# A change to a kernel

A Trainium2 kernel in Tile. Each change is traced through the code before it is run; then its result is given, and at the end why.

## The inputs

From the reference program:

~~~python
D_MODEL = 1024
BATCH = 1
SEQ = 512
DEPTH = 1
N_HEADS = 8
HEAD_DIM = 64
ATTN_WIDTH = N_HEADS * HEAD_DIM
Q_BLOCK = 128
CONV_WIDTH = D_MODEL // 2
CONV_KERNEL = 31
N_EXPERTS = 32
TOP_K = 4
D_EXPERT = D_MODEL
SWIGLU_LIMIT = 7.0
SWIGLU_ALPHA = 1.702
MOE_BLOCK = 128
RMS_EPS = 1e-5
LN_EPS = 1e-5
N_MOD = 6
COL_SIZES = (CONV_WIDTH, CONV_WIDTH,
             ATTN_WIDTH, ATTN_WIDTH, ATTN_WIDTH,
             N_HEADS,
             D_MODEL, D_MODEL)
IN_COLS = sum(COL_SIZES)
kernel_name = "hybrid_conv_fox_moe_block"
_drawn_inputs = setup_inputs
def setup_inputs(seed: int = 0) -> dict:
    key = jax.random.key(seed)
    ks = jax.random.split(key, 24)
    f32 = jnp.float32
    L, D = DEPTH, D_MODEL
    def nrm(k, shape, fan_in, mult=1.0):
        return jax.random.normal(k, shape, f32) * (mult * fan_in ** -0.5)
    return {
        "x": jax.random.normal(ks[0], (BATCH, SEQ, D), f32),
        "c": jax.random.normal(ks[1], (BATCH, D), f32),
        "w_ada": nrm(ks[2], (L, D, N_MOD * D), D, 0.5),
        "b_ada": 0.02 * jax.random.normal(ks[3], (L, N_MOD * D), f32),
        "norm1_g": 1.0 + 0.05 * jax.random.normal(ks[4], (L, D), f32),
        "w_in": nrm(ks[5], (L, D, IN_COLS), D),
        "b_forget": jax.random.uniform(ks[6], (L, N_HEADS), f32, 1.0, 4.0),
        "conv_w": nrm(ks[7], (L, CONV_KERNEL, CONV_WIDTH), CONV_KERNEL),
        "conv_b": 0.02 * jax.random.normal(ks[8], (L, CONV_WIDTH), f32),
        "conv_ln_g": 1.0 + 0.05 * jax.random.normal(ks[9], (L, CONV_WIDTH), f32),
        "conv_ln_b": 0.02 * jax.random.normal(ks[10], (L, CONV_WIDTH), f32),
        "w_conv_out": nrm(ks[11], (L, CONV_WIDTH, D), CONV_WIDTH),
        "w_attn_out": nrm(ks[12], (L, ATTN_WIDTH, D), ATTN_WIDTH),
        "w_out": nrm(ks[13], (L, D, D), D),
        "norm2_g": 1.0 + 0.05 * jax.random.normal(ks[14], (L, D), f32),
        "w_router": nrm(ks[15], (L, D, N_EXPERTS), D),
        "b_router": 0.01 * jax.random.normal(ks[16], (L, N_EXPERTS), f32),
        "w_exp_in": nrm(ks[17], (L, N_EXPERTS, D, 2 * D_EXPERT), D),
        "b_exp_in": 0.02 * jax.random.normal(ks[18], (L, N_EXPERTS, 2 * D_EXPERT), f32),
        "w_exp_out": nrm(ks[19], (L, N_EXPERTS, D_EXPERT, D), D_EXPERT),
        "b_exp_out": 0.02 * jax.random.normal(ks[20], (L, N_EXPERTS, D), f32),
        "final_g": 1.0 + 0.05 * jax.random.normal(ks[21], (D,), f32),
    }
def setup_inputs(seed=0):
    import zlib
    import numpy as np
    out = dict(_drawn_inputs(seed))
    spreads = {}
    factors = {'norm1_g': 4.135,
     'conv_b': 6.753,
     'conv_ln_g': 5.32,
     'conv_ln_b': 23.459,
     'b_router': 14.196,
     'b_exp_in': 8.0,
     'b_exp_out': 24.911,
     'norm2_g': 3.296}
    for name, (base, spread) in spreads.items():
        noise = np.random.default_rng([zlib.crc32(name.encode()), seed]).standard_normal(out[name].shape)
        drawn = base * np.exp(spread * noise) if base else spread * noise
        out[name] = __import__('jax').numpy.asarray(drawn.astype(out[name].dtype))
    for name, factor in factors.items():
        out[name] = (out[name] * factor).astype(out[name].dtype)
    return out
~~~

## The kernel

This version passes the check below. Parts that the changes do not touch are left out, as marked.

~~~python
import math
from contextlib import ExitStack
import concourse.bass as bass
import concourse.tile as tile
from concourse import mybir
from concourse._compat import with_exitstack
F32 = mybir.dt.float32
F32R = mybir.dt.float32r
BF = mybir.dt.bfloat16
I32 = mybir.dt.int32
U32 = mybir.dt.uint32
AF = mybir.ActivationFunctionType
OP = mybir.AluOpType
AX = mybir.AxisListType
PSUM = bass.MemoryType.PSUM
DRAM = bass.MemoryType.DRAM
P = 128
T = 512
D = 1024
NB = T // P
KC = D // P
NH = 8
HD = 64
CW = 512
NTAP = 31
NE = 32
TOPK = 4
FE = 1024
LIMIT = 7.0
ALPHA = 1.702
EPS = 1e-5
FAR = 8192.0
LAST = 2
NW2 = 5
TOP = LIMIT / (1.0 + math.exp(-ALPHA * LIMIT))
@with_exitstack
def hybrid_block(ctx, tc, x, c, w_ada, b_ada, norm1_g, w_in, b_forget, conv_w, conv_b, conv_ln_g,
# ... lines 38 to 40 left out
    MM = nc.tensor.matmul
    TR = nc.tensor.transpose
    ACT = nc.scalar.activation
    TT = nc.vector.tensor_tensor
    TS = nc.vector.tensor_scalar
    STT = nc.vector.scalar_tensor_tensor
# ... lines 47 to 51 left out
    K = ctx.enter_context(tc.tile_pool(name="const", bufs=1))
    W = ctx.enter_context(tc.tile_pool(name="wring", bufs=3))
    G = ctx.enter_context(tc.tile_pool(name="group", bufs=3))
    DR = ctx.enter_context(tc.tile_pool(name="scratch", bufs=1, space=DRAM))
    h2d = DR.tile([T, D], F32, name="h2d")
    x1d = DR.tile([T, D], F32, name="x1d")
    yd = DR.tile([T * TOPK, D], F32, name="yd")
    modd = DR.tile([4, D], F32, name="modd")
    def bc(src, n, parts=P):
        return bass.AP(tensor=src.tensor, offset=src.offset, ap=[[0, parts], [1, n]])
    def f32(ap):
        return ap.bitcast(F32)
    jp = K.tile([P, P], I32, name="jp")
    nc.gpsimd.iota(jp, pattern=[[1, P]], base=0, channel_multiplier=-1)
    ident = K.tile([P, P], F32, name="ident")
    TS(ident, jp, 0.0, None, op0=OP.is_equal)
    identb = K.tile([P, P], BF, name="identb")
    TS(identb, jp, 0.0, None, op0=OP.is_equal)
    strict = K.tile([P, P], BF, name="strict")
    TS(strict, jp, 0.0, None, op0=OP.is_gt)
    onesb = K.tile([P, P], BF, name="onesb")
    nc.vector.memset(onesb, 1.0)
    ones = K.tile([P, P], F32, name="ones")
    nc.vector.memset(ones, 1.0)
    slots = K.tile([P, P], BF, name="slots")
    nc.gpsimd.iota(slots, pattern=[[1, P]], base=1, channel_multiplier=0,
                   allow_small_or_imprecise_dtypes=True)
    eiota = K.tile([P, NE], F32, name="eiota")
    nc.gpsimd.iota(eiota, pattern=[[1, NE]], base=0, channel_multiplier=0,
                   allow_small_or_imprecise_dtypes=True)
    pcol = K.tile([P, 1], F32, name="pcol")
    nc.gpsimd.iota(pcol, pattern=[[0, 1]], base=0, channel_multiplier=1,
                   allow_small_or_imprecise_dtypes=True)
    pcol4 = K.tile([P, 1], F32, name="pcol4")
    TS(pcol4, pcol, 4.0, None, op0=OP.mult)
    info = K.tile([P, NB, NE, 6], BF, name="info")
# ... lines 88 to 90 left out
    kiota = K.tile([P, TOPK], F32, name="kiota")
    nc.gpsimd.iota(kiota, pattern=[[1, TOPK]], base=0, channel_multiplier=0,
                   allow_small_or_imprecise_dtypes=True)
    def rsqrt(dst, src, scale, pool, **kw):
        shape = list(dst.shape)
        v = pool.tile(shape, F32, name="rs_v", **(kw or {"bufs": 1}))
        t = pool.tile(shape, F32, name="rs_t", **(kw or {"bufs": 1}))
        TS(v, src, scale, EPS, op0=OP.mult, op1=OP.add)
        ACT(dst, v, AF.Sqrt)
        nc.vector.reciprocal(dst, dst)
        TT(t, dst, dst, op=OP.mult)
        STT(t, v, -0.5, t, op0=OP.mult, op1=OP.mult)
        STT(dst, t, 1.5, dst, op0=OP.add, op1=OP.mult)
    posb = K.tile([P, NB, NE], BF, name="posb")
    Gd = K.tile([P, NB, NE], F32, name="Gd")
    Mb = K.tile([P, NB, NE], BF, name="Mb")
    posf = K.tile([P, NB, NE], F32, name="posf")
    cnt = K.tile([P, NE], F32, name="cnt")
    v8 = K.tile([P, NB, 8], F32, name="v8")
    i8 = K.tile([P, NB, 8], U32, name="i8")
    tok0 = K.tile([P, 2], I32, name="tok0")
    mosti = K.tile([1, 1], I32, name="mosti")
    slot_tiles = {}
    AD = []
# ... lines 115 to 117 left out
    CG = 2568
    CA = CG + D
    COL = {"uv": 0, "ug": 512, "q": 1024, "k": 1536, "v": 2048, "gc": CG, "ga": CA}
    def raw_slot(dt=F32):
        t = pools[count[0] % len(pools)].tile([P, 2048], dt, name="w", tag="w")
        count[0] += 1
        return t
    def slot(*key):
# ... lines 126 to 128 left out
        if kind == "ada" and key[1]:
            t = AD[0].tile([P, 2048], F32, name="adaw")
        else:
            t = raw_slot()
        if kind in COL:
# ... lines 134 to 136 left out
        elif kind == "ada":
            if key[1] < 2:
                v = t
                nc.sync.dma_start(v, w_ada[key[2] * P:(key[2] + 1) * P, 2048 * key[1]:2048 * (key[1] + 1)])
            else:
                v = t.rearrange("p (c f) -> p c f", c=2)
                nc.sync.dma_start(v, w_ada[2 * key[2] * P:2 * (key[2] + 1) * P, D * (key[1] + 2):D * (key[1] + 3)]
                                  .rearrange("(c p) f -> p c f", p=P))
        elif kind in ("co", "ao"):
            src = (w_conv_out if kind == "co" else w_attn_out).rearrange("(c p) f -> p c f", p=P)
            v = t[:, :1024].rearrange("p (c f) -> p c f", c=4)
            nc.sync.dma_start(v, src[:, :, 256 * key[1]:256 * (key[1] + 1)])
# ... lines 149 to 151 left out
        elif kind == "w1":
            v = t
            nc.sync.dma_start(v, w1[key[1], key[2] * P:(key[2] + 1) * P, :])
        else:
            v = t
            nc.sync.dma_start(t.rearrange("p (c f) -> p c f", c=2),
# ... lines 158 to 160 left out
    def clear(i, zero):
        tc.keep_in_program_order(nc.gpsimd.dma_start(
            yd[256 * i:256 * i + 256].rearrange("(p j) d -> p j d", j=2),
            zero[:, None, :].to_broadcast([P, 2, D])))
    with ExitStack() as fx:
        Fk = fx.enter_context(tc.tile_pool(name="frontc", bufs=1))
        S = fx.enter_context(tc.tile_pool(name="page", bufs=26))
        M = fx.enter_context(tc.tile_pool(name="small", bufs=2))
        AD.append(fx.enter_context(tc.tile_pool(name="adaring", bufs=1)))
        PS = fx.enter_context(tc.tile_pool(name="ps", bufs=8, space=PSUM))
        def bank(name):
            return PS.tile([P, 512], F32, name=name, tag="b")
        def page(shape, dt, name):
            return S.tile(shape, dt, name=name, tag="p")
        def pages(n, shape, dt, name):
            return [page(shape, dt, f"{name}{i}") for i in range(n)]
        vrow = Fk.tile([76, P], F32, name="vrow")
# ... lines 178 to 182 left out
        nc.scalar.dma_start(vrow[72:76], conv_ln_b.rearrange("o (r p) -> (o r) p", p=P))
        cwr = page([NTAP, CW], F32, "cwr")
        nc.scalar.dma_start(cwr, conv_w)
        xt = pages(NB, [P, D], F32, "x")
        wf = Fk.tile([P, KC, 8], F32, name="wf")
        nc.scalar.dma_start(wf, w_in_v[:, :, 2560:2568])
        bfb = Fk.tile([P, 8], F32, name="bfb")
        nc.scalar.dma_start(bfb, bc(b_forget, 8))
        brb = Fk.tile([P, NE], F32, name="brb")
        nc.scalar.dma_start(brb, bc(b_router, NE))
        wr = Fk.tile([P, KC, NE], F32, name="wr")
# ... lines 194 to 196 left out
        vcol = Fk.tile([P, 76], F32, name="vcol")
        nc.vector.tensor_copy(vcol, pv[:, :76])
        cs = K.tile([P, 8], F32, name="cs")
        ACT(cs, vcol[:, 0:8], AF.Sigmoid)
        TT(cs, cs, vcol[:, 0:8], op=OP.mult)
        pw = bank("pw")
        for i in range(4):
            TR(pw[:, 32 * i:32 * i + NTAP], cwr[:, i * P:(i + 1) * P], ident[:NTAP, :NTAP])
        cw = Fk.tile([P, 4, NTAP], F32, name="cw")
        nc.vector.tensor_copy(cw, pw[:, :128].rearrange("p (a b) -> p a b", a=4)[:, :, :NTAP])
        zero = page([P, D], F32, "zero")
        nc.gpsimd.memset(zero, 0.0)
        acc = pages(2, [P, D], F32, "acc")
        def ada_acc(pc, k):
            w = slot("ada", pc, k)
            for i in range(2):
                if pc < 2:
                    wi, o, kk, new = w[:, i * D:(i + 1) * D], acc[i], k, k == 0
                else:
                    wi, o, kk, new = w[:, i, :], acc[0], 2 * k + i, k == 0 and i == 0
                if pc:
                    ACT(o if new else wi, wi, AF.Copy, scale=cs[:, kk:kk + 1])
                    if not new:
                        nc.gpsimd.tensor_tensor(o, o, wi, op=OP.add)
                elif new:
                    TS(o, wi, cs[:, kk:kk + 1], None, op0=OP.mult)
                else:
                    STT(o, wi, cs[:, kk:kk + 1], o, op0=OP.mult, op1=OP.add)
        def ada_cols(pc, dst):
            n = dst.shape[1]
            pa = bank("pa")
            for j in range(n):
                MM(pa[:, j:j + 1], acc[j // 8][:, (j % 8) * P:(j % 8 + 1) * P], ones[:, 0:1], start=(j == 0),
                   stop=(j == n - 1), skip_group_check=True)
            c0 = 16 + (16 * pc if pc < 2 else 16 + 8 * pc)
            TT(dst, pa[:, :n], vcol[:, c0:c0 + n], op=OP.add)
        def hk(t, k):
            return t[k // 2][:, k % 2, :]
        xnT = pages(4, [P, 2, T], F32, "xnT")
# ... lines 236 to 239 left out
        ss = Fk.tile([P, NB], F32, name="ss")
# ... lines 241 to 248 left out
        for k in range(KC):
            pt = bank("pt")
            for b in range(NB):
                TR(pt[:, b * P:(b + 1) * P], xt[b][:, k * P:(k + 1) * P], ident)
            ACT(hk(xnT, k), pt, AF.Copy)
        mod = Fk.tile([P, 16], F32, name="mod")
        ada_cols(0, mod)
        a1 = Fk.tile([P, 8], F32, name="a1")
# ... lines 257 to 260 left out
        for k in range(KC):
            ACT(hk(hh, k), hk(xnT, k), AF.Identity, scale=a1[:, k:k + 1], bias=mod[:, k:k + 1])
            t = M.tile([P, T], F32, name="sg", bufs=6)
            TS(t, hk(xnT, k), a1[:, k:k + 1], mod[:, k:k + 1], op0=OP.mult, op1=OP.add)
            hs_.append(t)
            if k:
                TT(hk(hl, k - 1), hs_[k - 1], f32(hk(hh, k - 1)), op=OP.subtract)
        TT(hk(hl, KC - 1), hs_[KC - 1], f32(hk(hh, KC - 1)), op=OP.subtract)
        order, ready = [], {}
        def split_next():
            if not order:
                return
            key, half = order.pop(0)
            raw = slot(*key)[:, :, half * P:(half + 1) * P]
            kc = raw.shape[1]
            hi = G.tile([P, kc, P], F32R, name="gh", tag="gh")
            lo = G.tile([P, kc, P], F32R, name="gl", tag="gl")
            ACT(hi, raw, AF.Copy)
            TT(lo, raw, f32(hi), op=OP.subtract)
            ready[key, half] = (hi, lo)
        def split_of(key, half):
            while (key, half) not in ready:
                split_next()
            while order and len(ready) < 3:
                split_next()
            return ready.pop((key, half))
        for j in range(4):
            order += [(("uv", j // 2), j % 2), (("ug", j // 2), j % 2)]
        for j in range(4):
            order += [(("q", j // 2), j % 2), (("k", j // 2), j % 2)]
        for n, g in enumerate(("ga", "gc")):
            for j in range(KC):
                order += [((g, j // 2), j % 2), (("co" if n else "ao", j // 2), j % 2)]
        def three(ps, hi, lo, ah, al, kc):
            calls = []
            for k in range(kc):
                calls.append(lambda k=k: MM(ps, hi(k), ah(k), start=(k == 0), stop=False))
                calls.append(lambda k=k: MM(ps, hi(k), al(k), start=False, stop=False))
                calls.append(lambda k=k: MM(ps, lo(k), ah(k), start=False, stop=(k == kc - 1)))
            return calls
        def zgroup(key, half, name):
            hi, lo = split_of(key, half)
            ps = bank(name)
            return ps, three(ps, lambda k: hi[:, k, :], lambda k: lo[:, k, :],
                             lambda k: hk(hh, k), lambda k: hk(hl, k), KC)
        def run(calls):
            for f in calls:
                f()
        apad = pages(2, [P, 2, T + NTAP - 1], F32, "apad")
        for t in apad:
            nc.gpsimd.memset(t[:, :, 0:NTAP - 1], 0.0)
        cacc = pages(2, [P, 2, T], F32, "cacc")
        conv_q = []
        def conv_chunk(j):
            for t in range(NTAP):
                def tap(t=t):
                    src = hk(apad, j)[:, t:t + T]
                    dst = hk(cacc, j)
                    if t == 0:
                        TS(dst, src, cw[:, j, 0:1], vcol[:, 64 + j:65 + j], op0=OP.mult, op1=OP.add)
                    else:
                        STT(dst, src, cw[:, j, t:t + 1], dst, op0=OP.mult, op1=OP.add)
                conv_q.append(tap)
        def taps(n):
            for _ in range(min(n, len(conv_q))):
                conv_q.pop(0)()
        def ada_row(pc):
            n, r = (16, 0) if pc == 1 else (8, pc)
            mc = Fk.tile([P, 16], F32, name="mc")
            ada_cols(pc, mc[:, :n])
            ps = bank("pm")
            TR(ps[:n, :P], mc[:, :n], ident)
            mr = Fk.tile([16, P], F32, name="mr")
            ACT(mr[:n], ps[:n, :P], AF.Copy)
            nc.gpsimd.dma_start(modd[r:r + n // 8].rearrange("r (j p) -> (r j) p", p=P), mr[:n])
        ada_todo = [(1, k) for k in range(KC)] + [(1, -1)] + [(2, k) for k in range(4)] + [(2, -1)]
        ada_todo += [(3, k) for k in range(4)] + [(3, -1)]
        ada_todo = [a for p in zip(ada_todo, [("z", i) for i in range(8)] + [None] * 20) for a in p if a]
        def ada_some(n):
            for _ in range(n):
                if not ada_todo:
                    return
                pc, k = ada_todo.pop(0)
                if pc == "z":
                    clear(k, zero)
                elif k < 0:
                    ada_row(pc)
                else:
                    ada_acc(pc, k)
        def split_v(hf):
            vh = pages(2, [P, 4, 260], F32R, "vh")
            vl = pages(2, [P, 4, 260], F32R, "vl")
            for q4 in range(2):
                ks = slice(4 * q4, 4 * q4 + 4)
                raw = slot("v", hf)[:, ks, :]
                fr = wf[:, ks, 4 * hf:4 * hf + 4]
                ACT(vh[q4][:, :, 256:260], fr, AF.Copy)
                TT(vl[q4][:, :, 256:260], fr, f32(vh[q4][:, :, 256:260]), op=OP.subtract)
                ACT(vh[q4][:, :, 0:256], raw, AF.Copy)
                TT(vl[q4][:, :, 0:256], raw, f32(vh[q4][:, :, 0:256]), op=OP.subtract)
            return vh, vl
        for j in range(4):
            pu, cu = zgroup(("uv", j // 2), j % 2, "pu")
            run(cu)
            taps(5)
            pg, cg = zgroup(("ug", j // 2), j % 2, "pg")
            if j == 3:
                vs = split_v(0)
            run(cg)
            sg = M.tile([P, T], F32, name="sg", bufs=6)
            ACT(sg, pg, AF.Sigmoid)
            TT(hk(apad, j)[:, NTAP - 1:], pu, sg, op=OP.mult)
            conv_chunk(j)
            taps(5 if j < 3 else 1)
            ada_some(2)
        V = pages(2, [P, 2, T], F32, "V")
        fl = Fk.tile([P, NB, 8], F32, name="fl")
        for hf in range(2):
            vh, vl = vs
            if hf == 0:
                vs = split_v(1)
            for b in range(NB):
                ts = slice(b * P, (b + 1) * P)
                ps = bank("pvv")
                for k in range(KC):
                    MM(ps[:, :260], hk(hh, k)[:, ts], vh[k // 4][:, k % 4, :], start=(k == 0), stop=False)
                    MM(ps[:, :260], hk(hh, k)[:, ts], vl[k // 4][:, k % 4, :], start=False, stop=False)
                    MM(ps[:, :260], hk(hl, k)[:, ts], vh[k // 4][:, k % 4, :], start=False, stop=(k == KC - 1))
                ACT(hk(V, b)[:, 256 * hf:256 * hf + 256], ps[:, :256], AF.Copy)
                TT(fl[:, b, 4 * hf:4 * hf + 4], ps[:, 256:260], bfb[:, 4 * hf:4 * hf + 4], op=OP.add)
                taps(3)
                ada_some(1)
        def log_sigmoid(dst, v, n):
            def tmp(name, dt=F32):
                return Fk.tile([P, n], dt, name="ls_" + name)
            a, nf, r, q, i32 = tmp("a"), tmp("n"), tmp("r"), tmp("q"), tmp("i", I32)
            STT(a, v, -1.0, v, op0=OP.mult, op1=OP.max)
            TS(a, a, 87.0, None, op0=OP.min)
            TS(i32, a, 1.4426950408889634, None, op0=OP.mult)
            nc.vector.tensor_copy(nf, i32)
            STT(r, nf, 0.693359375, a, op0=OP.mult, op1=OP.subtract)
            STT(r, nf, -2.12194440054690583e-4, r, op0=OP.mult, op1=OP.add)
            f = 1.0
            cf = []
            for i in range(1, 11):
                f *= i
                cf.append(1.0 / f)
            TS(q, r, cf[9], None, op0=OP.mult)
            for i in range(8, -1, -1):
                STT(q, q, cf[i], r, op0=OP.add, op1=OP.mult)
            TS(nf, nf, -8388608.0, 127 * 8388608.0, op0=OP.mult, op1=OP.add)
            nc.vector.tensor_copy(i32, nf)
            STT(q, q, 1.0, i32.bitcast(F32), op0=OP.add, op1=OP.mult)
            TS(a, q, 2.0, None, op0=OP.add)
            nc.vector.reciprocal(a, a)
            TT(a, a, q, op=OP.mult)
            TT(r, a, a, op=OP.mult)
            TS(q, r, 1.0 / 19, None, op0=OP.mult)
            for i in range(17, 1, -2):
                STT(q, q, 1.0 / i, r, op0=OP.add, op1=OP.mult)
            STT(q, q, 1.0, a, op0=OP.add, op1=OP.mult)
            TS(a, v, 0.0, None, op0=OP.min)
            STT(dst, q, -2.0, a, op0=OP.mult, op1=OP.add)
        tri = Fk.tile([P, P], F32, name="tri")
        TS(tri, jp, 0.0, None, op0=OP.is_ge)
        maskb = Fk.tile([P, P], BF, name="maskb")
        TS(maskb, jp, 0.0, -1e30, op0=OP.is_gt, op1=OP.mult)
        fl2 = fl.rearrange("p b h -> p (b h)")
        log_sigmoid(fl2, fl2, NB * 8)
        def forget_sums():
            pf = bank("pf")
            n = 0
            for b in range(NB):
                for bb in range(b + 1):
                    MM(pf[:, b * 8:b * 8 + 8], tri if bb == b else ones, fl[:, bb, :], start=(n == 0),
                       stop=(n == 9), skip_group_check=True)
                    n += 1
            FH = Fk.tile([P, NB, 8], F32R, name="FH")
            FL = Fk.tile([P, NB, 8], F32R, name="FL")
            pf3 = pf[:, :32].rearrange("p (b h) -> p b h", b=NB)
            nc.vector.tensor_copy(FH, pf3)
            TT(FL, pf3, f32(FH), op=OP.subtract)
            for C, o, sg in ((CQ, 2, 1.0), (CK, 0, -1.0)):
                TS(C[:, :, :, o], f32(FH), sg, None, op0=OP.mult)
                TS(C[:, :, :, o + 1], f32(FL), sg, None, op0=OP.mult)
        def forget_rows():
            pq, pk = bank("pq"), bank("pk")
            for b in range(NB):
                TR(pq[:32, b * P:(b + 1) * P], CQ[:, b].rearrange("p h i -> p (h i)"), ident)
                TR(pk[:32, b * P:(b + 1) * P], CK[:, b].rearrange("p h i -> p (h i)"), ident)
            ACT(FQ, pq[:32, :], AF.Copy)
            ACT(FK, pk[:32, :], AF.Copy)
        CQ = Fk.tile([P, NB, 8, 4], F32, name="CQ")
        CK = Fk.tile([P, NB, 8, 4], F32, name="CK")
        nc.gpsimd.memset(CQ, 1.0)
        nc.gpsimd.memset(CK, 1.0)
        FQ = M.tile([32, T], F32, name="FQ", bufs=1)
        FK = M.tile([32, T], F32R, name="FK", bufs=1)
        hi8 = Fk.tile([32, 8], F32, name="hi8")
        nc.gpsimd.iota(hi8, pattern=[[-4, 8]], base=0, channel_multiplier=1,
                       allow_small_or_imprecise_dtypes=True)
        hm8 = Fk.tile([32, 8], F32, name="hm8")
        TS(hm8, hi8, 0.0, None, op0=OP.is_ge)
        STT(hm8, hi8, 3.0, hm8, op0=OP.is_le, op1=OP.mult)
        scale = HD ** -0.5
        def qk_group(g):
            pq, cq = zgroup(("q", g // 2), g % 2, "zq")
            for f in cq[:-1]:
                f()
                yield
            cq[-1]()
            Q = page([P, 2, T], F32R, "Q")
            rs = [(slice(64 * a, 64 * a + 64), slice(64 - 64 * a, 128 - 64 * a)) for a in range(2)]
            for a, (r, o) in enumerate(rs):
                ACT(Q[r, a, :], pq[r, :], AF.Copy, scale=scale)
            for a, (r, o) in enumerate(rs):
                STT(Q[o, a, :], pq[r, :], scale, f32(Q[r, a, :]), op0=OP.mult, op1=OP.subtract)
            yield
            pk, ck = zgroup(("k", g // 2), g % 2, "zk")
            for f in ck[:-1]:
                f()
                yield
            ck[-1]()
            KH = page([P, 2, T], F32R, "KH")
            KL = page([P, 2, T], F32R, "KL")
            for a, (r, o) in enumerate(rs):
                ACT(KH[r, a, :], pk[r, :], AF.Copy)
            for a, (r, o) in enumerate(rs):
                ACT(KH[o, a, :], pk[r, :], AF.Copy)
                TT(KL[r, a, :], pk[r, :], f32(KH[r, a, :]), op=OP.subtract)
            for a, (r, o) in enumerate(rs):
                ACT(KL[o, a, :], f32(KL[r, a, :]), AF.Copy)
            qks[g] = (Q, KH, KL)
            yield
        qks = {}
        atH, atL = [], []
        for _ in qk_group(0):
            pass
        taps(5)
        forget_sums()
        qk1 = qk_group(1)
        for _ in range(24):
            next(qk1)
        forget_rows()
        taps(5)
        units = [(h, qb) for h in range(NH) for qb in range(NB)]
        fq, pt_t, st, po = {}, {}, {}, {}
        def score(h, qb):
            g, a = divmod(h, 2)
            Q, KH, KL = qks[g]
            if qb == 2 and h + 1 < NH or (h, qb) == (0, 0):
                h1 = h + 1 if qb else 0
                t = M.tile([32, T], F32R, name="fqh")
                ACT(t, FQ, AF.Copy, scale=hm8[:, h1:h1 + 1])
                fq[h1] = t
            n = (qb + 1) * P
            nn = max(n, 256)
            qs = slice(qb * P, qb * P + P)
            ps = bank("sc")
            MM(ps[:, :nn], Q[:, a, qs], KH[:, a, :nn], start=True, stop=False)
            MM(ps[:, :nn], Q[:, a, qs], KL[:, a, :nn], start=False, stop=False)
            MM(ps[:, :nn], fq[h][:, qs], FK[:, :nn], start=False, stop=False)
            MM(ps[:, qb * P:n], identb, maskb, start=False, stop=True)
            sm = M.tile([P, 2], F32, name="sm", bufs=8)
            nc.vector.tensor_reduce(sm[:, 0:1], ps[:, :n], axis=AX.X, op=OP.max, negate=True)
            pr = M.tile([P, T], F32, name="pr", tag="sg", bufs=6)
            ACT(pr[:, :n], ps[:, :n], AF.Exp, bias=sm[:, 0:1], accum_out=sm[:, 1:2])
            st[h, qb] = (pr, sm)
        def weigh(h, qb):
            pr, sm = st[h, qb]
            n = (qb + 1) * P
            nc.vector.reciprocal(sm[:, 1:2], sm[:, 1:2])
            ACT(pr[:, :n], pr[:, :n], AF.Copy, scale=sm[:, 1:2])
        def turn(h, qb):
            if qb == 0:
                pt_t[h] = pages(2, [P, 2, T], F32, "PT")
            pr, _ = st.pop((h, qb))
            ps = bank("tp")
            for kb in range(qb + 1):
                TR(ps[:, kb * P:(kb + 1) * P], pr[:, kb * P:(kb + 1) * P], ident)
            for i in range((qb + 2) // 2):
                k0, k1 = 2 * i, min(2 * i + 2, qb + 1)
                dst = pt_t[h][i][:, 0:k1 - k0, qb * P:(qb + 1) * P]
                src = ps[:, k0 * P:k1 * P].rearrange("p (k q) -> p k q", k=k1 - k0)
                if qb == 3 and i:
                    nc.vector.tensor_copy(dst, src)
                else:
                    ACT(dst, src, AF.Copy)
        def value(h):
            g, a = divmod(h, 2)
            if a == 0:
                po[g] = bank("po")
            for kb in range(NB):
                MM(po[g][64 * a:64 * a + 64, kb * P:], hk(V, kb)[:, HD * h:HD * h + HD],
                   hk(pt_t[h], kb)[:, kb * P:], start=(kb == 0), stop=(kb == NB - 1))
            if a == 1:
                if g % 2 == 0:
                    atH.append(page([P, 2, T], F32R, "atH"))
                    atL.append(page([P, 2, T], F32R, "atL"))
                ACT(hk(atH, g), po[g], AF.Copy)
                TT(hk(atL, g), po[g], f32(hk(atH, g)), op=OP.subtract)
        gate_ps = {}
        def gate_calls(i, key):
            ps, calls = zgroup((key, i // 2), i % 2, "zg")
            gate_ps[key, i] = ps
            for f in calls:
                f()
                yield
        def fillers():
            yield from qk1
            for g in range(2, 4):
                yield from qk_group(g)
            yield from gate_calls(0, "ga")
        fill = fillers()
        LAG = 4
        pend = []
        for i, (h, qb) in enumerate(units):
            while h // 2 not in qks:
                next(fill)
            score(h, qb)
            for _ in range(6):
                next(fill, None)
            if i:
                weigh(*units[i - 1])
            if i >= LAG:
                hh_, qq = units[i - LAG]
                turn(hh_, qq)
                if qq == NB - 1:
                    pend.append((i + 2, hh_))
            while pend and pend[0][0] <= i:
                value(pend.pop(0)[1])
            taps(2 if i % 2 else 1)
            if i % 4 == 2:
                ada_some(1)
        for _ in fill:
            pass
        weigh(*units[-1])
        mH, mL, ag = [], [], []
        def oproj(i, which, ah, al):
            hi, lo = split_of((which, i // 2), i % 2)
            ps = bank("po")
            run(three(ps, lambda k: hi[:, k, :], lambda k: lo[:, k, :],
                      lambda k: hk(ah, k), lambda k: hk(al, k), 4))
            return ps
        def gate(i, key):
            if (key, i) not in gate_ps:
                for _ in gate_calls(i, key):
                    pass
            g = M.tile([P, T], F32, name="sg", bufs=6)
            ACT(g, gate_ps.pop((key, i)), AF.Sigmoid)
            return g
        for _ in gate_calls(1, "ga"):
            pass
        for i in range(len(units) - LAG, len(units)):
            turn(*units[i])
        while pend:
            value(pend.pop(0)[1])
        for _ in gate_calls(2, "ga"):
            pass
        value(NH - 1)
        def ao_step(i):
            g = gate(i, "ga")
            ps = oproj(i, "ao", atH, atL)
            if i % 2 == 0:
                ag.append(page([P, 2, T], F32, "ag"))
            TT(hk(ag, i), g, ps, op=OP.mult)
        for i in range(3):
            ao_step(i)
            taps(8)
        taps(1000)
        ao_step(3)
        ada_some(1)
        pmu = bank("pmu")
        for j in range(4):
            MM(pmu, ones, hk(cacc, j), start=(j == 0), stop=(j == 3))
        nmu = M.tile([P, T], F32, name="nmu", bufs=1)
        ACT(nmu, pmu, AF.Copy, scale=1.0 / CW)
        sqs = []
        for j in range(4):
            TT(hk(cacc, j), hk(cacc, j), nmu, op=OP.subtract)
            sq = M.tile([P, T], F32, name="sg", bufs=6)
            ACT(sq, hk(cacc, j), AF.Square)
            sqs.append(sq)
        ao_step(4)
        ada_some(1)
        pvr = bank("pvr")
        for j in range(4):
            MM(pvr, ones, sqs[j], start=(j == 0), stop=(j == 3))
        rstd = M.tile([P, T], F32, name="nmu", bufs=1)
        rsqrt(rstd, pvr, 1.0 / CW, M, tag="sg", bufs=6)
        ao_step(5)
        aH = pages(2, [P, 2, T], F32R, "aH")
        aL = pages(2, [P, 2, T], F32R, "aL")
        def ln_out(j):
            a = hk(cacc, j)
            TT(a, a, rstd, op=OP.mult)
            TS(a, a, vcol[:, 68 + j:69 + j], vcol[:, 72 + j:73 + j], op0=OP.mult, op1=OP.add)
            sg = M.tile([P, T], F32, name="sg", bufs=6)
            ACT(sg, a, AF.Sigmoid)
            TT(a, a, sg, op=OP.mult)
            ACT(hk(aH, j), a, AF.Copy)
            TT(hk(aL, j), a, f32(hk(aH, j)), op=OP.subtract)
        ln_out(0)
        ln_out(1)
        ao_step(6)
        ln_out(2)
        ln_out(3)
        ao_step(7)
        for i in range(KC):
            g = gate(i, "gc")
            ps = oproj(i, "co", aH, aL)
            TT(g, g, ps, op=OP.mult)
            TT(g, g, hk(ag, i), op=OP.add)
            if i % 2 == 0:
                mH.append(page([P, 2, T], F32R, "mH"))
                mL.append(page([P, 2, T], F32R, "mL"))
            ACT(hk(mH, i), g, AF.Copy)
            TT(hk(mL, i), g, f32(hk(mH, i)), op=OP.subtract)
            ada_some(1)
        g1 = [M.tile([P, T], F32, name="g1", tag="fqh") for _ in range(2)]
        sh2 = page([P, D], F32, "sh2")
# ... lines 682 to 696 left out
        ss2 = Fk.tile([P, NB, 2], F32, name="ss2")
        xgs = [G.tile([P, D], F32, name="xg0", tag="gh"), G.tile([P, D], F32, name="xg1", tag="gl")]
# ... lines 699 to 701 left out
        def load_x(b):
            xrs[b] = G.tile([P, D], F32, name="xr", tag="gh")
            nc.gpsimd.dma_start(xrs[b], x2d[b * P:(b + 1) * P, :])
        def out_part(b, hf, ks):
            bs = slice(b * P, (b + 1) * P)
            hs = slice(hf * 512, hf * 512 + 512)
            if (b, hf) not in pbs:
                pbs[b, hf] = bank("pb")
            ps = pbs[b, hf]
            for k in ks:
                mh, ml = hk(mH, k)[:, bs], hk(mL, k)[:, bs]
                MM(ps, mh, woH[k][:, hs], start=(k == 0), stop=False)
                MM(ps, mh, woL[k][:, hs], start=False, stop=False)
                MM(ps, ml, woH[k][:, hs], start=False, stop=(k == KC - 1))
        def resid(b, hf):
            hs = slice(hf * 512, hf * 512 + 512)
            if hf == 0:
                h2s[b] = G.tile([P, D], F32, name="h2", tag="gl")
            t, xr = h2s[b][:, hs], xrs[b][:, hs]
            TT(t, pbs[b, hf], g1[hf], op=OP.mult)
            TT(xr, xr, t, op=OP.add)
            ACT(t, xr, AF.Square, accum_out=ss2[:, b, hf:hf + 1])
        def norm(b):
            bs = slice(b * P, (b + 1) * P)
            s2, h2, xr = ss2[:, b, 0:1], h2s[b], xrs[b]
            TT(s2, s2, ss2[:, b, 1:2], op=OP.add)
            rsqrt(s2, s2, 1.0 / D, Fk)
            for hf in range(2):
                hs = slice(hf * 512, hf * 512 + 512)
                STT(h2[:, hs], xr[:, hs], s2, A2[:, hs], op0=OP.mult, op1=OP.mult)
                TT(h2[:, hs], h2[:, hs], sh2[:, hs], op=OP.add)
            nc.gpsimd.dma_start(h2d[bs, :], h2)
            nc.gpsimd.dma_start(x1d[bs, :], xr)
        def logits(b):
            h2, h2T = h2s[b], []
            for hf in range(2):
# ... lines 738 to 741 left out
                h2T.append(M.tile([P, T], F32, name="h2T", tag="sg", bufs=6))
# ... lines 743 to 748 left out
        E4 = Fk.tile([P, NB, TOPK, NE], BF, name="E4")
        oh01 = Fk.tile([P, NB, 2, P], BF, name="oh01")
        def choose(b, pl):
            lg = M.tile([P, NE], F32, name="lg")
            TT(lg, pl[:, :NE], brb, op=OP.add)
            nc.vector.max(v8[:, b, :], lg)
            nc.vector.max_index(i8[:, b, :], v8[:, b, :], lg)
            TT(E4[:, b], eiota[:, None, :].to_broadcast([P, TOPK, NE]),
               i8[:, b, :TOPK, None].to_broadcast([P, TOPK, NE]), op=OP.is_equal)
            with nc.allow_low_precision("zeros and ones"):
                nc.vector.tensor_reduce(Mb[:, b, :], E4[:, b].rearrange("p k e -> p e k"), axis=AX.X, op=OP.add)
        def places(b):
            pr = prs[b] = bank("prk")
            for bb in range(b + 1):
                MM(pr[:, :NE], strict if bb == b else onesb, Mb[:, bb, :], start=(bb == 0), stop=(bb == b))
            STT(posb[:, b, :], pr[:, :NE], 1.0, Mb[:, b, :], op0=OP.add, op1=OP.mult)
            TT(oh01[:, b], slots[:, None, :].to_broadcast([P, 2, P]),
               posb[:, b, 0:2, None].to_broadcast([P, 2, P]), op=OP.is_equal)
            if b < NB - 1:
                STT(posf[:, b, :], pr[:, :NE], 1.0, Mb[:, b, :], op0=OP.add, op1=OP.mult)
# ... lines 769 to 794 left out
        def gather(e, idx):
            nc.gpsimd.indirect_dma_start(
                out=xgs[e % 2], out_offset=None, in_=h2d[:, :],
                in_offset=bass.IndirectOffsetOnAxis(ap=idx, axis=0),
                bounds_check=T - 1, oob_is_err=False)
# ... lines 800 to 802 left out
        nm = Fk.tile([P, NB], F32, name="nm")
        sm4 = Fk.tile([P, NB], F32, name="sm4")
        g4 = Fk.tile([P, NB, TOPK], F32, name="g4")
# ... lines 806 to 810 left out
        for b in range(NB):
            E2 = M.tile([P, TOPK, NE], F32, name="E2")
            TT(E2, E4[:, b], g4[:, b, :, None].to_broadcast([P, TOPK, NE]), op=OP.mult)
            nc.vector.tensor_reduce(Gd[:, b, :], E2.rearrange("p k e -> p e k"), axis=AX.X, op=OP.add)
            E3 = M.tile([P, TOPK, NE], F32, name="E3")
# ... lines 816 to 818 left out
        r = Fk.tile([P, NB, NE], F32, name="r")
# ... lines 820 to 829 left out
    with ExitStack() as ex:
        RW = dict(reuse_waits="tile")
        X = ex.enter_context(tc.tile_pool(name="xp", bufs=2, **RW))
        H = ex.enter_context(tc.tile_pool(name="hilo", bufs=4, **RW))
        W2 = ex.enter_context(tc.tile_pool(name="wring2", bufs=NW2, **RW))
        PT = ex.enter_context(tc.tile_pool(name="pst", bufs=2, space=PSUM, **RW))
        PH = ex.enter_context(tc.tile_pool(name="psh", bufs=1, space=PSUM, **RW))
        pools[:] = [W] * 3 + [W2] * NW2
        count[0] = 0
        dstx = X.tile([P, NE], I32, name="dstx", bufs=1)
        gat = X.tile([P, NE], F32, name="gat", bufs=1)
        tokf = X.tile([P, NE], F32, name="tokf", bufs=1)
        tokx = X.tile([P, NE], I32, name="tokx", bufs=1)
        ohs, pis = {}, {}
        def slot_oh(e):
            ohs[e] = X.tile([P, NB, P], BF, name="oh")
            TT(ohs[e], slots[:, None, :].to_broadcast([P, NB, P]),
               posb[:, :, e:e + 1].to_broadcast([P, NB, P]), op=OP.is_equal)
        def slot_mm(e):
            pis[e] = PT.tile([P, 512], F32, name="pi", tag="t")
            for b in range(NB):
                MM(pis[e][:, :6], ohs[e][:, b, :], info[:, b, e, :], start=(b == 0), stop=(b == NB - 1))
        def slot_out(e):
            si = X.tile([P, 6], F32, name="si")
            nc.vector.tensor_copy(si, pis[e][:, :6])
            ds = X.tile([P, 1], F32, name="ds")
            es = slice(e, e + 1)
            TT(ds, si[:, 0:1], si[:, 1:2], op=OP.add)
            TS(tokx[:, es], ds, 0.25, FAR / 4, op0=OP.mult, op1=OP.add)
            if e >= NE - LAST:
                TS(tokf[:, es], ds, 0.25, FAR / 4, op0=OP.mult, op1=OP.add)
            STT(dstx[:, es], ds, FAR, si[:, 2:3], op0=OP.add, op1=OP.add)
            STT(gat[:, es], si[:, 3:4], si[:, 4:5], si[:, 5:6], op0=OP.add, op1=OP.add)
        g2b = X.tile([P, D], F32, name="g2b", bufs=1)
        XT = {}
        def turn_x(e):
            hi = G.tile([P, KC, P], F32R, name="xh", tag="gh")
            lo = G.tile([P, KC, P], F32R, name="xl", tag="gl")
            for hf in range(2):
                ps = PT.tile([P, 512], F32, name="px", tag="t")
# ... lines 870 to 877 left out
        HT, HM, PSH, PSY = {}, {}, {}, {}
        def swiglu(e):
            ph = PSH[e]
            u = X.tile([P, FE], F32, name="sg_u", bufs=1)
            s = X.tile([P, FE], F32, name="sg_s", bufs=1)
            HM[e] = u
            def first():
                ACT(s, ph[:, :FE], AF.Sigmoid, scale=ALPHA)
                ACT(u, ph[:, FE:], AF.Identity, bias=1.0)
            return [first,
                    lambda: STT(s, ph[:, :FE], LIMIT, s, op0=OP.min, op1=OP.mult),
                    lambda: TS(u, u, LIMIT + 1.0, 1.0 - LIMIT, op0=OP.min, op1=OP.max),
                    lambda: STT(u, s, TOP, u, op0=OP.min, op1=OP.mult)]
        def turn_h(e):
            hi = X.tile([P, KC, P], F32R, name="hmh", bufs=1)
            lo = X.tile([P, KC, P], F32R, name="hml", bufs=1)
            for hf in range(2):
                ps = PT.tile([P, 512], F32, name="pz", tag="t")
# ... lines 896 to 903 left out
        def finish(e):
            y = X.tile([P, D], F32, name="y")
            STT(y, PSY[e], gat[:, e:e + 1], g2b, op0=OP.mult, op1=OP.mult)
            nc.gpsimd.indirect_dma_start(
                out=yd[:, :], out_offset=bass.IndirectOffsetOnAxis(ap=dstx[:, e:e + 1], axis=0),
                in_=y, in_offset=None, bounds_check=T * TOPK - 1, oob_is_err=False)
# ... lines 910 to 916 left out
        def split(key):
            raw = slot(*key)
            hi = H.tile([P, 2048], F32R, name="wh", tag="wh")
            lo = H.tile([P, 2048], F32R, name="wl", tag="wl")
            ACT(hi, raw, AF.Copy)
            TT(lo, raw, f32(hi), op=OP.subtract)
            parts[key] = (hi, lo)
        def mm_w1(e, k):
            if k == 0:
                PSH[e] = PH.tile([P, 2 * FE], F32, name="ph")
# ... lines 927 to 936 left out
        def mm_w2(e, k):
            if k == 0:
                PSY[e] = PH.tile([P, D], F32, name="py")
# ... lines 940 to 950 left out
        def end_loads():
# ... lines 952 to 959 left out
            for b in range(NB):
                x2s.append(G.tile([P, D], F32, name="x2", tag=("gh", "gl")[b % 2]))
# ... lines 962 to 966 left out
        def bias_rows():
# ... lines 968 to 973 left out
            pgt = PT.tile([P, 512], F32, name="pgt", tag="t")
# ... lines 975 to 981 left out
        def place(e, t):
            places_of[e] = t
            TS(t, end["tio"], tokf[:, e:e + 1], None, op0=OP.is_equal)
        def weighted(e):
            t = raw_slot(F32R)
            hi, lo = yhl[e] = t[:, 0:D], t[:, D:2 * D]
            raw = X.tile([P, D], F32, name="y")
            for hf in range(2):
                hs = slice(hf * 512, hf * 512 + 512)
                STT(raw[:, hs], PSY[e][:, hs], gat[:, e:e + 1], g2b[:, hs], op0=OP.mult, op1=OP.mult)
                ACT(hi[:, hs], raw[:, hs], AF.Copy)
                TT(lo[:, hs], raw[:, hs], f32(hi[:, hs]), op=OP.subtract)
# ... lines 994 to 996 left out
        b1s = X.tile([64, 2 * FE], F32R, name="b1s", bufs=1)
        b1r = [X.tile([64, FE], F32, name="y") for n in range(2)]
# ... lines 999 to 1007 left out
        sel = X.tile([64, NE], F32R, name="sel", bufs=1)
        self_ = X.tile([64, NE], F32, name="self", bufs=1)
        TT(self_, ident[:64, 0:32], ident[:64, 32:64], op=OP.add)
        nc.vector.tensor_copy(sel, self_)
        ssq = X.tile([P, NB], F32, name="ssq", bufs=1)
        rs_ = X.tile([P, NB], F32, name="rsx", bufs=1)
        later = []
        for i, (kind, e, k) in enumerate(steps):
# ... lines 1016 to 1019 left out
            if kind == "w1":
# ... lines 1021 to 1046 left out
                if k == 4 and e + 1 < NE:
                    turn_x(e + 1)
                if e + 2 < NE and (k == 4 if e else k == 7):
                    gather(e + 2, tokx[:, e + 2:e + 3])
                if k == KC - 1:
                    later = swiglu(e)
                    later.pop(0)()
                    if e in (0, NE - 1):
                        while later:
                            later.pop(0)()
            else:
                if e == NE - 1 and k == 0:
                    weighted(NE - 2)
# ... lines 1060 to 1066 left out
        pz = PH.tile([P, 2 * FE], F32, name="ph")
        pz = [pz[:, 512 * n:512 * n + 512] for n in range(4)]
        def combine(n, es, first):
            b, hf = divmod(n, 2)
            bs, hs = slice(b * P, (b + 1) * P), slice(hf * 512, hf * 512 + 512)
            if first:
                MM(pz[n], end["gt"][:, bs], end["B2"][:, hs], start=True, stop=False)
            for e in es:
                for j, part in enumerate(yhl[e]):
                    MM(pz[n], places_of[e][:, bs], part[:, hs], start=False, stop=(e == NE - 1 and j == 1))
        weighted(NE - 1)
        pz += [PT.tile([P, 512], F32, name="pz", tag="t") for _ in range(2)]
        py = PH.tile([P, D], F32, name="py")
# ... lines 1080 to 1083 left out
        def joined(b):
            for hf in range(2):
                hs = slice(hf * 512, hf * 512 + 512)
                TT(x2s[b][:, hs], pz[2 * b + hf], x2s[b][:, hs], op=OP.add)
            ACT(outs[b // 2][:, b % 2, :], x2s[b], AF.Square, accum_out=ssq[:, b:b + 1])
        def leave(b):
            rsqrt(rs_[:, b:b + 1], ssq[:, b:b + 1], 1.0 / D, X, bufs=2)
            o = outs[b // 2][:, b % 2, :]
            STT(o, x2s[b], rs_[:, b:b + 1], end["fg"], op0=OP.mult, op1=OP.mult)
            nc.sync.dma_start(out2d[b * P:(b + 1) * P, :], o)
# ... lines 1094 to 1098 left out
    def more_block(e, blk, tab, O, OW, PO):
        de = bass.ds(e, 1)
        ti = O.tile([P, NB, 7], F32, name="ti")
        nc.sync.dma_start(ti, tab[de].rearrange("o p b i -> p (o b) i"))
        tb = O.tile([P, NB, 6], BF, name="tb")
        nc.vector.tensor_copy(tb, ti[:, :, 0:6])
        pos = O.tile([P, NB], F32, name="pos")
        TS(pos, ti[:, :, 6], -float(P * blk), None, op0=OP.add)
        oh = O.tile([P, NB, P], BF, name="oh")
        TT(oh, slots[:, None, :].to_broadcast([P, NB, P]), pos[:, :, None].to_broadcast([P, NB, P]),
           op=OP.is_equal)
        pi = PO.tile([P, 512], F32, name="pi", tag="t", bufs=2)
        for b in range(NB):
            MM(pi[:, :6], oh[:, b, :], tb[:, b, :], start=(b == 0), stop=(b == NB - 1))
        si = O.tile([P, 6], F32, name="si")
        nc.vector.tensor_copy(si, pi[:, :6])
        ds = O.tile([P, 1], F32, name="ds")
        tok = O.tile([P, 1], I32, name="tok")
        dst = O.tile([P, 1], I32, name="dst")
        gt = O.tile([P, 1], F32, name="gt")
# ... lines 1119 to 1122 left out
        xg = O.tile([P, D], F32, name="xg")
# ... lines 1124 to 1127 left out
        def turned(src, name):
            hi = O.tile([P, KC, P], F32R, name=name + "h")
            lo = O.tile([P, KC, P], F32R, name=name + "l")
            for hf in range(2):
                ps = PO.tile([P, 512], F32, name="pt", tag="t", bufs=2)
# ... lines 1133 to 1140 left out
        def product(ps, src, xs, n, more):
            for k in range(KC):
                raw = OW.tile([P, 2 * FE], F32, name="raw")[:, :n]
                hi = OW.tile([P, 2 * FE], F32R, name="hi")[:, :n]
                lo = OW.tile([P, 2 * FE], F32R, name="lo")[:, :n]
                nc.sync.dma_start(raw, src(k))
                ACT(hi, raw, AF.Copy)
                TT(lo, raw, f32(hi), op=OP.subtract)
                for j, (l, r) in enumerate(((xs[0], hi), (xs[0], lo), (xs[1], hi))):
                    for o in range(0, n, 512):
                        MM(ps[:, o:o + 512], l[:, k, :], r[:, o:o + 512], start=(k == 0 and j == 0),
                           stop=(not more and k == KC - 1 and j == 2))
        ph = PO.tile([P, 2 * FE], F32, name="ph")
        product(ph, lambda k: w1[de, k * P:(k + 1) * P, :].rearrange("o p f -> p (o f)"), turned(xg, "x"),
                2 * FE, True)
        b1e = O.tile([1, 2 * FE], F32, name="b1e")
# ... lines 1157 to 1159 left out
        g = O.tile([P, FE], F32, name="g")
        u = O.tile([P, FE], F32, name="u")
        s = O.tile([P, FE], F32, name="s")
        TS(g, ph[:, :FE], LIMIT, None, op0=OP.min)
        ACT(s, g, AF.Sigmoid, scale=ALPHA)
        TS(u, ph[:, FE:], LIMIT, -LIMIT, op0=OP.min, op1=OP.max)
        STT(u, u, 1.0, g, op0=OP.add, op1=OP.mult)
        TT(u, u, s, op=OP.mult)
        py = PO.tile([P, D], F32, name="py")
        product(py, lambda k: w2[de, k * P:(k + 1) * P, :].rearrange("o p f -> p (o f)"), turned(u, "h"),
                D, False)
        y = O.tile([P, D], F32, name="y")
        ACT(y, py, AF.Copy, scale=gt)
# ... lines 1173 to 1177 left out
    with tc.If(most > P):
        with ExitStack() as ox:
            O = ox.enter_context(tc.tile_pool(name="clear", bufs=1))
            zero = O.tile([P, D], F32, name="zero")
# ... lines 1182 to 1184 left out
        with ExitStack() as ox:
            O = ox.enter_context(tc.tile_pool(name="more", bufs=1))
            OW = ox.enter_context(tc.tile_pool(name="more_w", bufs=2))
            OP_ = ox.enter_context(tc.tile_pool(name="more_ps", bufs=1, space=PSUM))
            OD = ox.enter_context(tc.tile_pool(name="more_d", bufs=1, space=DRAM))
            tab = OD.tile([NE, P, NB, 7], F32, name="tab")
            cntd = OD.tile([NE, 1], I32, name="cntd")
            big = O.tile([P, NE, NB, 7], F32, name="big")
# ... lines 1193 to 1195 left out
            cnti = O.tile([1, NE], I32, name="cnti")
            nc.vector.tensor_copy(cnti, cnt[0:1, :])
            nc.sync.dma_start(cntd.rearrange("e o -> o e"), cnti)
            with tc.For_i(0, NE, 1) as e:
                ce = O.tile([1, 1], I32, name="ce")
# ... lines 1201 to 1206 left out
        with ExitStack() as ox:
            E_ = ox.enter_context(tc.tile_pool(name="end", bufs=2))
            fgb = E_.tile([P, D], F32, name="fgb", bufs=1)
            nc.sync.dma_start(fgb, bc(final_g, D))
            g2b = E_.tile([P, D], F32, name="g2b", bufs=1)
            nc.sync.dma_start(g2b, modd[3:4, :].to_broadcast([P, D]))
            ydv = yd.rearrange("(t k) d -> t k d", k=TOPK)
            for b in range(NB):
                bs = slice(b * P, (b + 1) * P)
                yt = E_.tile([P, TOPK, D], F32, name="yt")
# ... lines 1217 to 1220 left out
                x2 = E_.tile([P, D], F32, name="x2")
                TT(x2, x2s[b], yt[:, 0, :], op=OP.add)
                s = E_.tile([P, 1], F32, name="se")
# ... lines 1224 to 1227 left out
_INS = ['x', 'c', 'w_ada', 'b_ada', 'norm1_g', 'w_in', 'b_forget', 'conv_w', 'conv_b', 'conv_ln_g',
        'conv_ln_b', 'w_conv_out', 'w_attn_out', 'w_out', 'norm2_g', 'w_router', 'b_router', 'w_exp_in',
        'b_exp_in', 'w_exp_out', 'b_exp_out', 'final_g']
_OUTS = [((1, T, D), 'float32')]
def kernel(**inputs):
# ... lines 1233 to 1239 left out
    for name in _INS:
        a = _np.ascontiguousarray(inputs[name])
        arrays[f"in_{name}_dram"] = a
        args.append(nc.dram_tensor(f"in_{name}_dram", a.shape, _mybir.dt.from_np(a.dtype), kind="ExternalInput").ap())
    for i, (shape, dtype) in enumerate(_OUTS):
        dt = _mybir.dt.from_np(_np.dtype(dtype))
        args.append(nc.dram_tensor(f"out_{i}_dram", shape, dt, kind="ExternalOutput").ap())
# ... lines 1247 to 1252 left out
~~~

## The check

Each version is built for the chip and then run in the instruction-level simulator with its race detector on. The run must end, and the outputs must be finite and agree with the reference within bounds. A version can fail by a data race, a semaphore race, a deadlock, NaN or inf, wrong values, a read of memory that it has not written, or a refusal by the build. The simulator fills memory that was never written with NaN and refuses most reads of bytes that still belong to an earlier tile. Tile gives a tile its slot at its first write; tiles of one tag take their slots in the order in which the code first writes them, while other ready work may be reordered; a deadlock over slots is found when the kernel is built. The race detector takes semaphore waits and drains, with what follows from them, as order. Queue order serves between TensorE's matmuls and transposes, except in the row-tile case below; on another engine it does not order a compute instruction's write after an earlier compute instruction's read, whatever the distance. It also counts as data races, when nothing orders them, two engines on one PSUM bank and 32-partition quadrant, reads included; two matmuls from different row tiles of one tiling mode into one bank and quadrant; and two Pool instructions in which different Q7 cores both read or both write the same 16 partitions, the cores being counted from each operand's start partition. A wait on an engine's compute instruction covers its earlier compute instructions. Most reads of SBUF or PSUM bytes last written under another tensor's name are refused, padding included.

## Change 1, to the kernel above

~~~diff
--- before.py
+++ after.py
@@ -359,26 +359,11 @@
                 ACT(vh[q4][:, :, 0:256], raw, AF.Copy)
                 TT(vl[q4][:, :, 0:256], raw, f32(vh[q4][:, :, 0:256]), op=OP.subtract)
             return vh, vl
-        for j in range(4):
-            pu, cu = zgroup(("uv", j // 2), j % 2, "pu")
-            run(cu)
-            taps(5)
-            pg, cg = zgroup(("ug", j // 2), j % 2, "pg")
-            if j == 3:
-                vs = split_v(0)
-            run(cg)
-            sg = M.tile([P, T], F32, name="sg", bufs=6)
-            ACT(sg, pg, AF.Sigmoid)
-            TT(hk(apad, j)[:, NTAP - 1:], pu, sg, op=OP.mult)
-            conv_chunk(j)
-            taps(5 if j < 3 else 1)
-            ada_some(2)
         V = pages(2, [P, 2, T], F32, "V")
         fl = Fk.tile([P, NB, 8], F32, name="fl")
+        vs = [split_v(0), split_v(1)]
         for hf in range(2):
-            vh, vl = vs
-            if hf == 0:
-                vs = split_v(1)
+            vh, vl = vs[hf]
             for b in range(NB):
                 ts = slice(b * P, (b + 1) * P)
                 ps = bank("pvv")
@@ -388,8 +373,6 @@
                     MM(ps[:, :260], hk(hl, k)[:, ts], vh[k // 4][:, k % 4, :], start=False, stop=(k == KC - 1))
                 ACT(hk(V, b)[:, 256 * hf:256 * hf + 256], ps[:, :256], AF.Copy)
                 TT(fl[:, b, 4 * hf:4 * hf + 4], ps[:, 256:260], bfb[:, 4 * hf:4 * hf + 4], op=OP.add)
-                taps(3)
-                ada_some(1)
         def log_sigmoid(dst, v, n):
             def tmp(name, dt=F32):
                 return Fk.tile([P, n], dt, name="ls_" + name)
@@ -427,6 +410,18 @@
         TS(maskb, jp, 0.0, -1e30, op0=OP.is_gt, op1=OP.mult)
         fl2 = fl.rearrange("p b h -> p (b h)")
         log_sigmoid(fl2, fl2, NB * 8)
+        for j in range(4):
+            pu, cu = zgroup(("uv", j // 2), j % 2, "pu")
+            run(cu)
+            taps(5)
+            pg, cg = zgroup(("ug", j // 2), j % 2, "pg")
+            run(cg)
+            sg = M.tile([P, T], F32, name="sg", bufs=6)
+            ACT(sg, pg, AF.Sigmoid)
+            TT(hk(apad, j)[:, NTAP - 1:], pu, sg, op=OP.mult)
+            conv_chunk(j)
+            taps(5 if j < 3 else 1)
+            ada_some(2)
         def forget_sums():
             pf = bank("pf")
             n = 0
@@ -590,7 +585,7 @@
             while pend and pend[0][0] <= i:
                 value(pend.pop(0)[1])
             taps(2 if i % 2 else 1)
-            if i % 4 == 2:
+            if i % 2 == 0:
                 ada_some(1)
         for _ in fill:
             pass
~~~

### Trace

1. Hunks in order.
   - Hunk 1 cuts the `uv`/`ug` loop from before V, and sets `vs = [split_v(0), split_v(1)]`, read by `vs[hf]`. It touches pool "page" (tag "p", 26 slots), ring "w" (3 slots) and the bank tag "b".
   - Hunk 2 drops `taps(3)` and `ada_some(1)` from the V loop: 24 taps and 8 ada items.
   - Hunk 3 puts the `uv`/`ug` loop after `log_sigmoid`, without `split_v`.
   - Hunk 4 runs `ada_some(1)` on even i, 16 times where it was 8.

2. Names: `vs` is a list bound before `vs[hf]`. `split_v` needs `slot`, `wf`, `page`; V needs `hh`, `hl`, `bfb`. All are written earlier, and none comes from the moved loop. `conv_q`, `apad`, `ada_todo` precede both positions. `fl` gets all 32 columns from the two hf trips before `log_sigmoid(fl2, ...)`. `forget_sums` is called later still.

3. Weight ring: can v0, v1 fill "w" against open keys? Previously `split_v(0)` ran with q0 and k0 held for their second halves. Now `order` is untouched when both v loads occur, and each is finished by its ACT/TT splits in `split_v`, so its slot frees. Then uv0, ug0 come in. After the last `ug` pop, `ready` holds q0 and k0 half 0, two gh/gl pairs, with three bufs. Pressure falls. The cache in `slot` (lines 126 to 128) is left out; the two calls per v key remain adjacent.

4. Does every ada item still run in time? `ada_todo` has 19 entries; paired with 8 clears it holds 27. Calls: 8 in the moved loop, 0 in V, 16 in units (i = 0, 2, ..., 30), total 24; before it was 8+8+8 = 24. Two more follow `ao_step(3)` and `ao_step(4)`, then the KC loop supplies the last. `modd` rows are thus written as before by the end of units.

5. Taps: the moved loop pops 5, 10, 10, 6 = 31. Two `taps(5)` give 41, where it was 65. Units pop 1.5 per trip, 48 in all, giving 89 of 124; `taps(1000)` empties the rest before `pmu` reads `cacc`. Each tap follows the `apad` write, since `conv_chunk(j)` comes after that TT.

6. Page slots in V: zero 1, acc 2, hh 4, hl 4 (their tiles sit in left-out lines; four pages each is taken from `hk` over KC), apad 2, vh/vl 8, V 2 = 23; `cacc` is not yet written. That fits 26.

7. Page slots in units is the delicate point: zero, acc[1] and apad[0] now live longer. Item 15 (the last clear) pops at i=14, item 16 `(1,-1)` at i=16, and tap 62 falls at i=13. Is there a trip needing a 27th slot? A slot is taken at first write; `pt_t[h][1]` is first written at qb=2.
   - Start: zero 1, acc 2, hh/hl 8, apad 2, cacc[0] 1, V 2 = 16; Q0, KH0, KL0, Q1 make 20.
   - i=3 KH1, KL1: 22. i=4: 23. i=6: 24.
   - i=7: group 0 is done after `score(1,3)`, Q2 arrives: 22. i=8: 23. i=9 `value(0)`: 21. i=10: 22. i=11 KH2, KL2: 24.
   - i=12 PT2 first page: 25. i=13 `value(1)` releases PT1 and takes atH, atL: 25; taps free apad[0]: 24.
   - i=14 PT2 second page: 25; tap 63 first writes cacc[1]: 26, exactly full. The clear then frees zero: 25.
   - i=15: group 1 is done, Q3: 23. i=16: PT3, then `ada_row(1)` frees acc[1]: 23.
   - i=17: 21. i=18: 22. i=19: 24. i=20: 25. i=21 `value(3)`: 23. i=23: 21.
   The peak is 26 of 26, so every first write has a slot released by code above it. No cycle forms.

8. PSUM: `ada_row(1)` moves to i=16 and takes `pa` and `pm`. Held there are one zk bank and short-lived sc/tp banks; po[1] comes at i=17. Eight banks are enough. Its `start=(j == 0)` followed by disjoint columns matches the Trainium skill's PSUM idiom of one clear per bank, and `pa` is alone in its bank.

9. Order: `clear` writes yd from gpsimd, now partly in units; the scatters into yd come in the expert phase, behind the same tile's dependencies. `acc` overwrites for pc=1 follow `ada_cols(0, mod)` through tile tracking. No operand, dtype or engine is new. Tags "sg", "mc" and "mr" keep their sizes.

10. Weighing: no fault was found. The riskiest access is the first write of cacc[1] at i=14 at full page occupancy, closed by tap 62 freeing apad[0] at i=13 and `value(1)` having freed PT1. The remaining doubt is the hidden hh/hl and `slot` lines. The forecast is a pass.

Verdict before the run: it passes the check (chance of passing: 87 in 100).

### Result

The version passed the check.

## Why change 1 passed

A near version produced NaN or inf:

~~~text
NonfiniteError: modd_69 has 131072 nan elements, 100%
~~~

From that version to this one:

~~~diff
--- before.py
+++ after.py
@@ -586,5 +586,5 @@
                 value(pend.pop(0)[1])
             taps(2 if i % 2 else 1)
-            if i % 4 == 2:
+            if i % 2 == 0:
                 ada_some(1)
         for _ in fill:
~~~

The place most likely to break is the count of `ada_some` calls. `ada_todo` holds 19 accumulate and row items plus 8 clears, 27 in all, and `(3, -1)` is last. Only that item makes `ada_row` write row 3 of `modd`. Hunk 2 removes 8 calls.

Hunk 4 gives them back: `if i % 2 == 0:` fires on 16 of 32 units. The calls are then 8 in the `uv`/`ug` loop, 16 in the units, 2 beside `ao_step(3)` and `ao_step(4)`, and up to 8 in the KC loop: 34, the total of the passing kernel. Item 27 is popped on the first KC trip.

The near version keeps `if i % 4 == 2:`, 8 unit calls, so 8 + 8 + 2 + 8 = 26. `(3, -1)` is never popped and row 3 is never written. The message's 131072 elements are 128 × 1024, one row broadcast as in `modd[3:4, :].to_broadcast([P, D])`, all NaN. The message names `modd` but not the row, so row 3 is the likely reading; the printed counts leave no other row unwritten. The expert phase's load of `g2b` is among the lines left out.

The deciding rule comes from the code and the check: where a queue is drained by counted calls, the item that writes a result must be popped before that result is read, and the simulator fills memory that was never written with NaN.

On a chip. No chip run of this version is shown, and a pass in the simulator leaves that open.

The trace in hindsight. The forecast was right. Step 4 decided it: 27 items, 24 calls by the end of the units, two more, then the KC loop supplies the last. Its closing words, "written as before by the end of units", are false: row 3 comes from item 27, popped on the first KC trip, while 24 items are gone when the units end. Rows 0 and 1 follow call 17 (i=16) and row 2 call 22 (i=26).

The recounts of steps 5 to 7 hold: 31, 41, 89 taps; 23 pages; peak 26. Step 7 ranked page space as the chief risk, above the call count. Steps 3, 6 and 7 rest partly on left-out lines (`pools`, hh and hl); the pass settles those doubts for this version in the simulator.

To carry over. When a change moves or drops calls that drain a work list by count, add up all the calls against the list's length and find which call pops the last item, before the first read of what it writes.
